# A change to a kernel

A Trainium2 kernel in Tile. Each change is traced through the code before it is run; then its result is given, and at the end why.

## The inputs

From the reference program:

~~~python
D_MODEL = 1024
BATCH = 1
SEQ = 1024
DEPTH = 1
CTX_LEN = 256
GRID_W = 64
D_RNN = 1024
N_LRU_BLOCKS = 16
LRU_BLOCK = D_RNN // N_LRU_BLOCKS
CONV_W = 4
LRU_C = 8.0
N_HEADS = 16
HEAD_DIM = 64
D_NA = N_HEADS * HEAD_DIM
WIN_R = 8
WIN_C = 16
QBLK_C = 16
KBLK_C = 32
ROPE_BASE = 10000.0
N_EXPERTS = 16
D_EXPERT = 2048
EC_CAPACITY = 2
IN_SIZES = (D_RNN, D_RNN, D_NA, D_NA, D_NA, D_MODEL, D_MODEL)
N_IN = sum(IN_SIZES)
EPS = 1e-6
NEG_INF = -1e30
kernel_name = 'hybrid_rglru_natten_ecmoe_dit_layer'
_drawn_inputs = setup_inputs
def setup_inputs(seed: int = 0) -> dict:
    key = jax.random.key(seed)
    ks = jax.random.split(key, 24)
    f32 = jnp.float32
    def nrm(k, shape, fan_in):
        return jax.random.normal(k, shape, f32) * (fan_in ** -0.5)
    def small(k, shape):
        return 0.02 * jax.random.normal(k, shape, f32)
    u = jax.random.uniform(ks[14], (DEPTH, 2, D_RNN), f32, minval=0.9, maxval=0.999)
    p = u ** (1.0 / LRU_C)
    lam = jnp.log(p) - jnp.log1p(-p)
    return {
        'x': jax.random.normal(ks[0], (BATCH, SEQ, D_MODEL), f32),
        'c': jax.random.normal(ks[1], (BATCH, D_MODEL), f32),
        'ctx': jax.random.normal(ks[2], (BATCH, CTX_LEN, D_MODEL), f32),
        'c_ctx': jax.random.normal(ks[3], (D_MODEL,), f32),
        'w_mod': nrm(ks[4], (DEPTH, D_MODEL, 6 * D_MODEL), D_MODEL),
        'b_mod': small(ks[5], (DEPTH, 6 * D_MODEL)),
        'w_in': nrm(ks[6], (DEPTH, D_MODEL, N_IN), D_MODEL),
        'b_in': small(ks[7], (DEPTH, N_IN)),
        'conv_w': nrm(ks[8], (DEPTH, CONV_W, D_RNN), CONV_W),
        'conv_b': small(ks[9], (DEPTH, D_RNN)),
        'lru_wa': nrm(ks[10], (DEPTH, 2, N_LRU_BLOCKS, LRU_BLOCK, LRU_BLOCK), LRU_BLOCK),
        'lru_ba': small(ks[11], (DEPTH, 2, D_RNN)),
        'lru_wi': nrm(ks[12], (DEPTH, 2, N_LRU_BLOCKS, LRU_BLOCK, LRU_BLOCK), LRU_BLOCK),
        'lru_bi': small(ks[13], (DEPTH, 2, D_RNN)),
        'lru_lambda': lam,
        'na_rpb': 0.1 * jax.random.normal(ks[15], (DEPTH, N_HEADS, 2 * WIN_R - 1, 2 * WIN_C - 1), f32),
        'w_proj_rnn': nrm(ks[16], (DEPTH, D_RNN, D_MODEL), D_RNN),
        'w_proj_na': nrm(ks[17], (DEPTH, D_NA, D_MODEL), D_NA),
        'w_out': nrm(ks[18], (DEPTH, D_MODEL, D_MODEL), D_MODEL),
        'w_router': nrm(ks[19], (DEPTH, D_MODEL, N_EXPERTS), D_MODEL),
        'w_exp_gate': nrm(ks[20], (DEPTH, N_EXPERTS, D_MODEL, D_EXPERT), D_MODEL),
        'w_exp_up': nrm(ks[21], (DEPTH, N_EXPERTS, D_MODEL, D_EXPERT), D_MODEL),
        'w_exp_down': nrm(ks[22], (DEPTH, N_EXPERTS, D_EXPERT, D_MODEL), D_EXPERT),
        'final_norm': 1.0 + small(ks[23], (D_MODEL,)),
    }
def setup_inputs(seed=0):
    import zlib
    import numpy as np
    out = dict(_drawn_inputs(seed))
    spreads = {}
    factors = {'lru_ba': 22.211, 'lru_bi': 8.0, 'na_rpb': 23.407, 'final_norm': 8.725}
    for name, (base, spread) in spreads.items():
        noise = np.random.default_rng([zlib.crc32(name.encode()), seed]).standard_normal(out[name].shape)
        drawn = base * np.exp(spread * noise) if base else spread * noise
        out[name] = __import__('jax').numpy.asarray(drawn.astype(out[name].dtype))
    for name, factor in factors.items():
        out[name] = (out[name] * factor).astype(out[name].dtype)
    return out
~~~

## The kernel

This version passes the check below. Parts that the changes do not touch are left out, as marked.

~~~python
from collections import deque
from itertools import chain, repeat
import numpy as np
import concourse.bacc as bacc
import concourse.bass as bass
import concourse.tile as tile
from concourse import mybir
from concourse.bass_utils import run_bass_kernel_spmd
from concourse.masks import make_identity
F32 = mybir.dt.float32
F32R = mybir.dt.float32r
I32 = mybir.dt.int32
# ... lines 13 to 43 left out
SKIP1, SKIP2 = 7, 7
# ... lines 45 to 52 left out
class Stream:
# ... lines 54 to 56 left out
        self.lo_engine, self.held = k.nc.vector, []
# ... lines 58 to 108 left out
        slot = self.pfree.popleft()
        hi = slot[0].tile([128, 2048], F32R, name=slot[1] + "h", tag=slot[1] + "h")
        lo = slot[0].tile([128, 2048], F32R, name=slot[1] + "l", tag=slot[1] + "l")
# ... lines 112 to 125 left out
        self.held = []
    def drop(self):
        later, self.held = self.held[1:], self.held[:1]
        self.release()
        self.held = later
# ... lines 131 to 143 left out
        hi, lo = self.take(hold, most)
        return hi.rearrange("p (k n) -> p k n", k=8), lo.rearrange("p (k n) -> p k n", k=8)
def weave(*gens):
    live = [[0.0, n, g] for n, g in enumerate(gens)]
    while live:
        live.sort(key=lambda e: (e[0], e[1]))
        e = live[0]
        try:
            e[0] = next(e[2])
        except StopIteration:
            live.remove(e)
class Kernel:
    def __init__(self, tc, I, out, dbg=None):
        self.tc, self.nc, self.I, self.out, self.dbg = tc, tc.nc, I, out, dbg or {}
# ... lines 158 to 213 left out
        I = self.I
# ... lines 215 to 266 left out
    def unit(self, out, hi, lo, c0, tok, n, step=None):
# ... lines 268 to 272 left out
    def stage_qkv(self):
        nc, I, S = self.nc, self.I, self.S
# ... lines 275 to 355 left out
        def later(g):
            for k in range(9):
                if k < 8:
                    turn(g, k, "pt")
                if k > 0:
                    fill(g, k - 1)
                yield
# ... lines 363 to 374 left out
        def modulate(i, copy):
            pm = ps.tile([4, 256], F32, name="pt", tag="pt", bufs=2)
            for k in range(8):
                if i in parts:
                    for n, part in enumerate(parts[i]):
# ... lines 380 to 384 left out
        def columns(i):
            a, h = i // 4, i % 4 // 2
            if h not in pcs:
                pcs[h] = ps.tile([128, 4, 2, 4], F32, name="pv", tag="pv", bufs=2)
# ... lines 389 to 421 left out
        units = [ps.tile([128, 512], F32, name="pq", tag="pq", bufs=4) for x in range(2)]
        def products(x, w, ks):
            hi, lo = w
            cs = slice((x % 2) * 128, (x % 2 + 1) * 128)
            for k in ks:
                self.mm3(units[x], hi[:, k, cs], lo[:, k, cs], self.xh[:, k, :512], self.xl[:, k, :512], k == 0, k == 7)
# ... lines 428 to 440 left out
        units += [ps.tile([128, 512], F32, name="pq", tag="pq", bufs=4) for x in range(2)]
# ... lines 442 to 480 left out
            load(1)
            for _ in range(IDLE):
                yield
            for g in range(4):
                acc = pl.tile([128, D], F32, name="macc", tag="macc", bufs=2)
                rows = []
                for n in range(2):
                    rows.append(pl.tile([1, 512], F32, name="mrow", tag="mrow", bufs=2))
                    nc.sync.dma_start(rows[n], I["bmod"][g:g + 1, n * 512:(n + 1) * 512])
                for i in range(4):
                    w = ws.popleft()
                    a = acc[:, i * 256:(i + 1) * 256]
                    nc.vector.tensor_scalar(a, w[:, 0:256], sil_c[:, 0:1], None, op0=ALU.mult)
                    for k in range(1, 8):
                        nc.vector.scalar_tensor_tensor(a, w[:, k * 256:(k + 1) * 256], sil_c[:, k:k + 1], a,
                                                       op0=ALU.mult, op1=ALU.add)
                        if k == 3:
                            yield
                    load(4 * g + i + 2)
                    yield
                for n in range(2):
                    ns = slice(n * 512, (n + 1) * 512)
                    r = rows[n]
                    pm = ps.tile([1, 512], F32, name="pt", tag="pt", bufs=2)
                    nc.tensor.matmul(pm, self.ones, acc[:, ns], start=True, stop=True)
                    nc.vector.tensor_add(r, r, pm)
                    if g == 0:
                        nc.vector.tensor_scalar(r, r, 0.5, None, op0=ALU.mult)
                    elif g == 2:
                        nc.vector.tensor_scalar(r, r, 1.0, None, op0=ALU.add)
                    nc.sync.dma_start(self.d_mod[g:g + 1, ns], r)
                    yield
        side = []
        def beside():
            for s in side:
                next(s, None)
        def evict(which, g, x, pm, n):
            r = p.tile([128, 512], F32, name="qr", tag=f"qr{x}", bufs=2)
            if which == "q":
                nc.scalar.activation(r[:, :n], pm[:, :n], AF.Identity, scale=0.125,
                                     bias=bq8[:, 2 * g + x:2 * g + x + 1])
            else:
                nc.scalar.activation(r[:, :n], pm[:, :n], AF.Identity, bias=self.pk("bk", 2 * g + x))
            return r
        def turned(which, g, a, b, tok, n):
            if tok < SEQ:
                cs, sn = cos[:, tok:tok + n], sin[:, tok:tok + n]
                t1 = p.tile([128, 512], F32, name="t1", tag="t1", bufs=2)
                t2 = p.tile([128, 512], F32, name="t2", tag="t2", bufs=2)
                nc.vector.tensor_mul(t1, a, cs)
                nc.gpsimd.tensor_mul(t2, b, sn)
                nc.vector.tensor_mul(a, a, sn)
                nc.gpsimd.tensor_mul(b, b, cs)
                nc.vector.tensor_sub(t1, t1, t2)
                nc.vector.tensor_add(b, a, b)
                a = t1
            dst = self.d_q if which == "q" else self.d_k
            out_parts(dst, g, 0, a, tok, n)
            out_parts(dst, g, 1, b, tok, n)
        def rotary(which, g, hi, lo, tok, n, steps=(None, None)):
            ab = []
            for x in range(2):
                pm = ps.tile([128, 512], F32, name="pq", tag="pq", bufs=4)
                self.unit(pm[:, :n], hi, lo, x * 128, tok, n, steps[x])
                ab.append(evict(which, g, x, pm, n))
                beside()
            turned(which, g, *ab, tok, n)
        def late(gen, skip):
            steps = chain(repeat(None, skip), gen)
            return lambda: next(steps, None)
        hat(1)
        for k in (4, 5):
            products(0, q, (k,))
            products(1, q, (k,))
            turn(0, k + 2, "pt")
            products(2, kw, (k,))
            products(3, kw, (k,))
            fill(0, k + 2)
        for t in range(8, 10):
            load_x(t, nc.gpsimd)
# ... lines 561 to 569 stand in the diff
                products(x, w, (k,))
                next(more, None)
            units[x] = evict("qk"[x // 2], 0, x % 2, units[x], 512)
        for g in range(4):
            if g == 0:
                hi, lo = kw
                rotary("q", 0, *q, 512, 512, (lambda: next(more, None),) * 2)
# ... lines 577 to 583 stand in the diff
                nc.gpsimd.dma_start(bv, raw(I["bv"], 0, [[0, 128], [1, D]]))
                side = [mod_rows()]
                rotary("k", 0, hi, lo, 1024, 256)
            else:
                hi, lo = S.take8()
                for tok in (0, 512):
                    rotary("q", g, hi, lo, tok, 512)
                hi, lo = S.take8()
                for tok, n in ((0, 512), (512, 512), (1024, 256)):
                    rotary("k", g, hi, lo, tok, n)
            hi, lo = S.take8()
            for t2 in range(5):
                pm = ps.tile([128, 2, 256], F32, name="pv", tag=("pv", "pt")[t2 % 2], bufs=2)
                for u in range(2):
                    t = 2 * t2 + u
                    for k in range(8):
                        xs = slice(t * 128, (t + 1) * 128)
                        self.mm3(pm[:, u, :], self.xh[:, k, xs], self.xl[:, k, xs], hi[:, k, :], lo[:, k, :],
                                 k == 0, k == 7)
                o = pl.tile([128, 2, 256], F32, name="vo", tag="vo", bufs=4)
                nc.vector.tensor_add(o, pm, bv[:, None, g * 256:(g + 1) * 256].to_broadcast([128, 2, 256]))
                nc.sync.dma_start(raw(self.d_v, 2 * t2 * 128 * D + g * 256, [[D, 128], [128 * D, 2], [1, 256]]), o)
                beside()
        for s in side:
            for _ in s:
                pass
        cps.__exit__(None, None, None)
        cpl.__exit__(None, None, None)
        cp.__exit__(None, None, None)
    def softplus_neg(self, pool):
        nc = self.nc
        lam = self.pk("lam")
        n = 16
        t = pool.tile([128, NT], F32, name="xc", tag="xc", bufs=1)
        a, e, z, z2, acc = (t[:, i * n:(i + 1) * n] for i in range(5))
        nc.vector.tensor_scalar(a, lam, -1.0, None, op0=ALU.mult)
        nc.vector.tensor_tensor(a, a, lam, op=ALU.max)
        nc.scalar.activation(e, a, AF.Exp, scale=-1.0)
        nc.vector.tensor_scalar(z, e, 2.0, None, op0=ALU.add)
        nc.vector.reciprocal(z, z)
        nc.vector.tensor_mul(z, z, e)
        nc.vector.tensor_mul(z2, z, z)
        nc.vector.memset(acc, 1.0 / 17)
        for m in (15, 13, 11, 9, 7, 5, 3, 1):
            nc.vector.tensor_mul(acc, acc, z2)
            nc.vector.tensor_scalar(acc, acc, 1.0 / m, None, op0=ALU.add)
        nc.vector.tensor_mul(acc, acc, z)
        nc.vector.tensor_scalar(a, lam, -1.0, 0.0, op0=ALU.mult, op1=ALU.max)
        nc.vector.scalar_tensor_tensor(acc, acc, 2.0, a, op0=ALU.mult, op1=ALU.add)
        cneg = self.const.tile([128, n], F32, name="cneg")
        cpos = self.const.tile([128, n], F32, name="cpos")
        nc.vector.tensor_scalar(cneg, acc, -4.0, None, op0=ALU.mult)
        nc.vector.tensor_scalar(cpos, acc, 4.0, None, op0=ALU.mult)
        return cneg, cpos
    def stage_lru(self):
        nc, I, S = self.nc, self.I, self.S
        tgp, ctg = self.open_("tgp", side="right", bufs=1)
        last, clast = self.open_("lru3", side="right", bufs=1)
        p, cp = self.open_("lru2", side="right", bufs=1)
        first, cfirst = self.open_("lru1", side="right", bufs=1)
        ps, cps = self.open_("psl", bufs=1, space=PSUM)
        cneg, cpos = self.softplus_neg(first)
        for a, b in (("lba", "lbi"), ("bgr", "bgn")):
            v = self.par[:, _cols[a][0]:_cols[b][1]]
            nc.vector.tensor_scalar(v, v, 0.5, None, op0=ALU.mult)
        lwr = [(last, first)[i].tile([128, 4, 128], F32, name=f"lwr{i}") for i in range(2)]
        for t in lwr:
            nc.gpsimd.memset(t, 0.0)
        lat, ctx = slice(CTX, NT), slice(0, CTX)
        T = {}
        def proj():
            done, ntg = 0.0, 0
            def both():
                hi, lo = S.take()
                return hi.rearrange("p (k n) -> p k n", k=8), lo.rearrange("p (k n) -> p k n", k=8)
            def inputs(j):
                nonlocal done
                assert j == 0 or ("conv", j - 1) in T
                lw = lwr[j % 2]
                for b in range(2):
# ... lines 664 to 710 left out
            for kind, j in LRU_ORDER:
                yield from (inputs(j) if kind == "in" else gates(j))
# ... lines 713 to 730 left out
        def chain():
# ... lines 732 to 734 left out
            for j in range(9):
                if j == 8:
                    yield from tail(7, hsum, done, step)
# ... lines 738 to 767 left out
                for d in range(2):
# ... lines 769 to 772 left out
                    for i, o in enumerate((tr, ti)):
# ... lines 774 to 813 left out
        cfirst.__exit__(None, None, None)
        cp.__exit__(None, None, None)
        clast.__exit__(None, None, None)
        ctg.__exit__(None, None, None)
        self.c_xn.__exit__(None, None, None)
    def stage_attn(self):
        nc, I, S = self.nc, self.I, self.S
        self.hip2, self.c_hip2 = self.open_("hip2", side="right", bufs=1)
        p, cp = self.open_("attn", side="right", bufs=1)
        po, cpo = self.open_("attno", side="right", bufs=1)
        pk, cpk = self.open_("attnk", side="right", bufs=1)
        pb, cpb = self.open_("attnb", side="right", bufs=1)
        pl, cpl = self.open_("attnl", side="right", bufs=1)
        ps, cps = self.open_("psa", bufs=1, space=PSUM)
        L = {}
        def load_head(h):
            if h >= HEADS:
                return
            pool = pl if h % 4 < 2 else pk
            q = pool.tile([128, SEQ], F32R, name="q", tag="q", bufs=2)
            nc.sync.dma_start(q.bitcast(F32), self.d_q[h].bitcast(F32))
            ks = []
            for part in range(2):
                t = pool.tile([128, NT], F32R, name=f"k{part}", tag=f"k{part}", bufs=2)
                nc.sync.dma_start(t.bitcast(F32), self.d_k[h, part].bitcast(F32))
                ks.append(t)
            L["h", h] = (q, ks)
        def load_v(h):
            if h < HEADS:
                v = (po if h % 4 else pb).tile([128, 10, 128], F32, name="v", tag="v")
                nc.sync.dma_start(v, raw(self.d_v, (h // 2) * 128, [[D, 128], [128 * D, 10], [1, 128]]))
                L["v", h // 2] = v
        def load_bias(h):
            if h < HEADS:
                b = (pb if h % 4 < 2 else po).tile([128, BCOLS], F32, name="bias", tag=f"bias{h % 4}")
                nc.sync.dma_start(b, self.I["bias"][h])
                L["b", h] = b
        def keys(s):
            if s == 0:
                return 256, 0, 512, ((256, 0, 256), (512, SEQ, 256)), (0, 1, 8, 9)
            if s == 7:
                return 256, 896, 512, ((256, SEQ, 256), (512, 6 * 128, 256)), (8, 9, 6, 7)
            return 256, 256, 640, ((256, SEQ, 256), (512, (s - 1) * 128, 384)), (8, 9, s - 1, s, s + 1)
        units = [(pr, s, i) for pr in range(8) for s in range(8) for i in range(2)]
        state = {}
        def score(n):
            pr, s, i = units[n]
            h = 2 * pr + i
            q, ks = L["h", h]
            b = L["b", h]
            c0, b0, w, segs, tiles = keys(s)
            sp = ps.tile([128, 1024], F32, name="sp", tag="sp", bufs=2)
            for a, k0, m in segs:
                for part in range(2):
                    nc.tensor.matmul(sp[:, a:a + m], q[:, s * 128:(s + 1) * 128], ks[part][:, k0:k0 + m],
                                     start=part == 0, stop=part == 1)
            e = p.tile([128, 640], F32, name="e", tag="e", bufs=5)
            mx = p.tile([128, 4], F32, name="mx", tag="mx", bufs=6)
            nc.vector.tensor_tensor_reduce(e[:, :w], sp[:, c0:c0 + w], b[:, b0:b0 + w], 1.0, -3.0e38,
                                           op0=ALU.add, op1=ALU.max, accum_out=mx[:, 0:1])
            nc.vector.tensor_scalar(mx[:, 1:2], mx[:, 0:1], -1.0, None, op0=ALU.mult)
            state[n] = [e, mx]
        def expo(n):
            w = keys(units[n][1])[2]
            e, mx = state[n]
            nc.scalar.activation(e[:, :w], e[:, :w], AF.Exp, bias=mx[:, 1:2], accum_out=mx[:, 2:3])
        def scale(n):
            pr, s, i = units[n]
            w = keys(s)[2]
            e, mx = state[n]
            nc.vector.reciprocal(mx[:, 3:4], mx[:, 2:3])
            nc.vector.tensor_scalar(e[:, :w], e[:, :w], mx[:, 3:4], None, op0=ALU.mult)
        def turn(n):
            pr, s, i = units[n]
            w = keys(s)[2]
            e, mx = state[n]
            pt = ps.tile([128, 640], F32, name="pt", tag="pt", bufs=1)
            for c in range(w // 128):
                nc.tensor.transpose(pt[:, c * 128:(c + 1) * 128], e[:, c * 128:(c + 1) * 128], self.ident)
            et = p.tile([128, 640], F32, name="et", tag="et", bufs=5)
# ... lines 894 to 913 stand in the diff
                lo = po.tile([128, 512], F32R, name="yol", tag="yol", bufs=1)
                nc.vector.tensor_sub(lo, pv, hi)
                for d, t in zip(self.d_yn, (hi, lo)):
                    nc.gpsimd.dma_start(d[pr, :, (s // 4) * 512:(s // 4 + 1) * 512].bitcast(F32), t.bitcast(F32))
        def attend():
            load_head(0)
            load_head(1)
            load_bias(0)
            load_bias(1)
            load_v(0)
            N = len(units)
            for n in range(N + 6):
                if n < N:
                    h = units[n][0] * 2 + 2
                    if n % 16 == 2:
                        load_head(h)
                    if n % 16 == 4:
                        load_bias(h)
                        load_bias(h + 1)
                    if n % 16 == 6:
                        load_head(h + 1)
                    if n % 16 == 8:
                        load_v(h)
                    if n == N - 10:
                        cpl.__exit__(None, None, None)
                        cpb.__exit__(None, None, None)
                        self.ring2, self.c_ring2 = self.open_("ring2", bufs=1)
                    if n == N - 1:
                        self.yn = {0: self.fetch_y(0)}
                    score(n)
                yield n
                if 0 <= n - BEHIND < N:
                    turn(n - BEHIND)
                if 0 <= n - 5 < N:
                    values(n - 5)
                if n < N:
                    expo(n)
                if 0 <= n - 1 < N:
                    scale(n - 1)
        def project():
            def fetch(hf):
                ys = []
                for part, d in zip("hl", self.d_yr):
                    ys.append(self.halves(part))
                    for i, t in enumerate(ys[-1]):
                        nc.sync.dma_start(t.bitcast(F32), raw(d.bitcast(F32), i * 4 * 128 * SEQ + hf * 512,
                                                              [[SEQ, 128], [128 * SEQ, 4], [1, 512]]))
                return ys
            tgs = {}
            def fetch_gate(hf, j):
                if hf < 2:
                    tgs[hf, j] = p.tile([128, 512], F32, name="tgl", tag="tgl", bufs=2)
                    nc.sync.dma_start(tgs[hf, j], self.d_tgr[j, :, hf * 512:(hf + 1) * 512])
            fetch_gate(0, 0)
            yh, yl = fetch(0)
            for hf in range(2):
                cs = slice(hf * 512, (hf + 1) * 512)
                for i in range(4):
                    hi, lo = S.take8(most=0)
                    more = S.split_by(4)
                    for x in range(2):
                        j = 2 * i + x
                        xs = slice(x * 128, (x + 1) * 128)
                        tg = tgs.pop((hf, j))
                        fetch_gate(hf + (j + 1) // 8, (j + 1) % 8)
                        pm = ps.tile([128, 512], F32, name="pr", tag="pr", bufs=1)
                        for k in range(8):
                            yield
                            self.mm3(pm, hi[:, k, xs], lo[:, k, xs], yh[k // 4][:, k % 4], yl[k // 4][:, k % 4],
                                     k == 0, k == 7)
                            if k % 4 == 2:
                                next(more, None)
                        m = po.tile([128, 512], F32, name="m1", tag="m1", bufs=2)
                        nc.vector.scalar_tensor_tensor(m, tg, 1.0, pm, op0=ALU.add, op1=ALU.mult)
                        nc.gpsimd.dma_start(self.d_m1[j, :, cs], m)
                    for _ in more:
                        pass
                if hf == 0:
                    yh, yl = fetch(1)
                yield
        count, products = 0, project()
        for n in attend():
            if n == 0:
                next(products)
            due = min(64, (n - P0) * 64 // P1) + max(0, min(64, (n - P2) * 64 // P3))
# ... lines 999 to 1004 stand in the diff
        cpk.__exit__(None, None, None)
        cpo.__exit__(None, None, None)
        cp.__exit__(None, None, None)
    def fetch_y(self, hf):
        ys = [], []
        for i in range(2):
            for part, (d, y) in enumerate(zip(self.d_yn, ys)):
                name = f"ring2{2 * i + part}"
                t = self.ring2.tile([128, 2048], F32R, name=name, tag=name).rearrange("p (k n) -> p k n", k=4)
                self.nc.sync.dma_start(t.bitcast(F32), raw(d.bitcast(F32), i * 4 * 128 * SEQ + hf * 512,
                                                           [[SEQ, 128], [128 * SEQ, 4], [1, 512]]))
                y.append(t)
        return ys
    def stage_merge(self):
        nc, I, S = self.nc, self.I, self.S
        self.sel, self.c_sel = self.open_("select", side="right", bufs=1)
        rt, self.c_route = self.open_("route", side="right", bufs=1)
        self.rt = rt
        p, cp = self.open_("merge", bufs=1)
        mix, c_mix = self.open_("mix", side="right", bufs=1)
        ps, cps = self.open_("psm", bufs=1, space=PSUM)
        wr = self.par[:, _cols["wr"][0]:_cols["wr"][1]].rearrange("p (k e) -> p k e", k=8)
        room = self.sel.tile([128, 2048], F32, name="sel")
        def some(n):
            some.at += n
            return room[:, some.at - n:some.at]
        some.at = 0
        aff = some(128).rearrange("p (s e) -> p s e", s=8)
        self.An = p.tile([16, SEQ], F32, name="An")
        self.one = some(128)
        nc.gpsimd.memset(self.one, 1.0)
        xts, rstds, rows = {}, {}, {}
        ss = some(16).rearrange("p (s i) -> p s i", s=8)
        S.part_slots(self.hip2, "x0", "x1")
        nc.scalar.preload_act_table_set("natural_log_exp_and_others")
        wide = rt.tile([128, 512], F32, name="wide", tag="wide")
        nc.gpsimd.dma_start(wide[:, :256].rearrange("p (i n) -> p i n", i=2), I["tiles"])
        tiles = some(128).bitcast(BF16).rearrange("p (i n) -> p i n", i=2)
        nc.gpsimd.tensor_copy(tiles.rearrange("p i n -> p (i n)"), wide[:, :256])
        mr = p.tile([128, 512], F32, name="r", tag="r", bufs=2)[:16, :128]
        nc.gpsimd.dma_start(mr, raw(self.d_mod, D, [[128, 16], [1, 128]]))
        wr2 = p.tile([128, 8, 16], F32, name="wr2")
        cst = some(16)
        self.mod2 = mc = self.pk("convw")[:, :16]
        wsh = some(16)
        def router(step):
            pt = ps.tile([128, 16], F32, name="pa", tag="pa", bufs=1)
            if step == 0:
                nc.tensor.transpose(pt, mr, self.ident[:16, :16])
                nc.vector.tensor_copy(mc, pt)
                nc.vector.tensor_mul(wr2, wr, mc[:, 0:8, None].to_broadcast([128, 8, 16]))
                nc.vector.tensor_reduce(wsh, wr2.rearrange("p k e -> p e k"), axis=AX.X, op=ALU.add)
                nc.vector.tensor_mul(wr2, wr, mc[:, 8:16, None].to_broadcast([128, 8, 16]))
            else:
                nc.tensor.matmul(pt, self.one, wsh, start=True, stop=True)
                nc.vector.tensor_copy(cst, pt)
        def load_x(s, eng):
            xts[s] = p.tile([128, D + 16], F32, name="xt", tag="xt", bufs=4)
            eng.dma_start(xts[s][:, :D], I["x"][s])
        def load_row():
            rows["g1"] = p.tile([128, D], F32, name="row_g1")
            nc.scalar.dma_start(rows["g1"], raw(self.d_mod, 0, [[0, 128], [1, D]]))
        def add_up(s, i2, pm, eng):
            ns = slice(i2 * 512, (i2 + 1) * 512)
            r = p.tile([128, 512], F32, name="r", tag="r", bufs=2)
            nc.vector.tensor_mul(r, pm, rows["g1"][:, ns])
            given("dve", 0.7 + 0.7 * (eng is nc.vector))
            eng.tensor_add(xts[s][:, ns], xts[s][:, ns], r)
        def squares(s, i2):
            junk = p.tile([128, 512], BF16, name="junk", tag="junk", bufs=1)
            nc.scalar.activation(junk, xts[s][:, i2 * 512:(i2 + 1) * 512], AF.Square, scale=D ** -0.5,
                                 accum_out=ss[:, s, i2:i2 + 1])
            if i2 == 1:
                nc.scalar.dma_start(self.strip(self.d_acc, s), xts[s][:, :D])
        def roots(s, n):
            v, y, t = (p.tile([128, n], F32, name=f"rs{i}", tag=f"rs{i}_{n}", bufs=2) for i in range(3))
            nc.vector.scalar_tensor_tensor(v, ss[:, s:s + n, 0], EPS, ss[:, s:s + n, 1], op0=ALU.add, op1=ALU.add)
            nc.scalar.activation(t, v, AF.Ln)
            nc.scalar.activation(y, t, AF.Exp, scale=-0.5)
            roots2[s] = (n, v, y, t)
# ... lines 1085 to 1101 left out
            pt = ps.tile([128, 4, 128], F32, name="pt", tag="pt", bufs=2)
# ... lines 1103 to 1163 left out
        def ordered(x, y, ds):
            for n, d in enumerate(ds):
# ... lines 1166 to 1170 left out
        def merged(out, a, b, tmp):
            nc.vector.tensor_tensor(out, a, b[:, ::-1], op=ALU.max)
            yield 0.3
            yield from ordered(out, tmp, (64, 32, 16, 8, 4, 2, 1))
# ... lines 1175 to 1183 left out
        def sorted_pair(s, out):
            half = halves.pop(s)
            yield from top(both[:, :64], half[:, :64], 64)
# ... lines 1187 to 1200 left out
            yield from ordered(out, both, (32, 16, 8, 4, 2, 1))
        def select():
# ... lines 1203 to 1211 left out
            yield from top(w[1], w[0], CAP)
# ... lines 1213 to 1224 left out
            yield from merged(w[0], lists[0], lists[1], w[1])
            yield from merged(w[0], lists[2], lists[3], lists[0])
            yield from merged(w[0], w[1], lists[0], lists[1])
            while 5 not in ready:
                yield LAG
            yield from sorted_pair(4, pair)
            ready.add("pair")
            yield from merged(w[0], pair[:, :128], pair[:, 128:], lists[0])
            yield from merged(w[0], lists[0], lists[1], lists[2])
# ... lines 1234 to 1240 left out
        def steps():
            while work["dve"] < work["pe"] + AHEAD:
                r = next(chosen, LAG)
# ... lines 1244 to 1249 left out
        def later(n, f, *a):
            todo.setdefault(now[0] + n, []).append((f, a))
# ... lines 1252 to 1265 left out
        def mixed(hf, n, hi, lo, x, mh, ml):
# ... lines 1267 to 1286 left out
            if hf == 1 and j < 7:
                later(1, parts, m1, j, mh, ml)
# ... lines 1289 to 1294 left out
        def product(pm, i, t, hi, lo, mh, ml, ks=range(8)):
# ... lines 1296 to 1301 left out
        for hf in range(2):
# ... lines 1303 to 1322 left out
            if hf == 0:
                for i in range(4):
                    hi, lo = S.take8(most=0)
                    for t in range(4):
# ... lines 1327 to 1334 left out
                        if i % 2 == 1:
                            add_up(t, i // 2, pms[t], nc.gpsimd)
                            later(2, squares, t, i // 2)
# ... lines 1338 to 1346 left out
                later(2, roots, 0, 4)
                later(3, roots_b, 0)
                for s in range(4):
                    for i2 in range(2):
                        later(s + 1, turn_x, s, i2)
                        later(s + 2, logits, s, i2)
                    later(s + 3, softmax, s)
                    later(s + 4, softmax_b, s)
                    later(s + 6, turn_an, s)
                    later(3 * s + 5, normed, s)
                    later(3 * s + 5, store, s)
                    later(3 * s + 9, load_x, s + 4, nc.sync)
                later(7, ready.add, 3)
        S.slots(self.ring2, *(f"ring2{i}" for i in range(4)))
        ws = []
        for t in range(4):
            s = 4 + t
            for i in range(4):
# ... lines 1365 to 1381 left out
                if i % 2 == 1:
                    add_up(s, i // 2, pm, nc.vector if i == 3 else nc.gpsimd)
                    if t < 3 or i == 1:
                        later(1, squares, s, i // 2)
                        later(1 if i == 3 else 2, turn_x, s, i // 2)
                if i == 3:
                    later(0 if t == 3 else 1, logits, s, 0)
                    if t < 3:
                        later(1, roots, s, 1)
                        later(2, logits, s, 1)
                        later(2, roots_b, s)
                        later(3, softmax, s)
                        later(3, softmax_b, s)
                        if s == 5:
                            later(A1, turn, 4)
                            later(A2, turn_b, 4)
                            later(A2, ready.add, s)
                        later(5, turn_an, s)
                        later(6, normed, s)
                        later(6, store, s)
                tick(last=t == 3 and i == 3)
        def between(n):
            for _ in range(n):
                next(chosen, None)
# ... lines 1406 to 1429 left out
        while "pair" not in ready:
            next(chosen)
# ... lines 1432 to 1440 left out
        self.places(ps, some, tau, tiles, lists[1], w[1], pair[:, :128], pair[:, 128:])
# ... lines 1442 to 1463 left out
    def places(self, ps, some, tau, tiles, gt, w, eq, v):
# ... lines 1465 to 1471 left out
        nc.tensor.matmul(pc, tiles[:, 1], cnt_b, start=True, stop=False)
        nc.tensor.matmul(pc[:, 1:2], tiles[:, 0], cnt_b[:, 0:1], start=False, stop=True)
# ... lines 1474 to 1484 left out
    def stage_experts(self):
        nc, I, S, rt = self.nc, self.I, self.S, self.rt
# ... lines 1487 to 1502 left out
            pl = ps.tile([128, 2], F32, name="pt", tag="pt", bufs=2)
# ... lines 1504 to 1529 left out
                pt = ps.tile([128, 4, 128], F32, name="pt", tag="pt", bufs=2)
# ... lines 1531 to 1554 left out
        for e in range(NEXP):
# ... lines 1556 to 1560 left out
                pt = ps.tile([128, 4, 128], F32, name="pt", tag="pt", bufs=2)
# ... lines 1562 to 1611 left out
            if e == NEXP - 1:
                break
# ... lines 1614 to 1640 left out
    def stage_final(self, p, po, gate, g2):
# ... lines 1642 to 1645 left out
        def squares(i):
            rows = [self.mine] if i == 4 else [self.tails[i][:, a] for a in range(2)]
            n = len(rows)
            for a, x in enumerate(rows):
# ... lines 1650 to 1694 left out
def body(tc, I, out, dbg=None):
# ... lines 1696 to 1742 left out
def prep(x, c, ctx, c_ctx, w_mod, b_mod, w_in, b_in, conv_w, conv_b, lru_wa, lru_ba, lru_wi, lru_bi, lru_lambda,
# ... lines 1744 to 1747 left out
    off = {n: i * D for i, n in enumerate(("yg", "xr", "q", "k", "v", "gr", "gn"))}
    qc, kc = _qk_columns(off["q"]), _qk_columns(off["k"])
    qkv = []
# ... lines 1751 to 1776 left out
    same = p[:, None] % 16 == p[None, :] % 16
    tiles = np.stack([same, same & (p[:, None] // 16 < p[None, :] // 16)], 1).astype(np.float32)
    return {
        "tiles": tiles, "x": np.ascontiguousarray(A(x)[0].reshape(16, 8, 8, D).transpose(1, 0, 2, 3)).reshape(8, 128, D), "ctx": A(ctx)[0], "pk": packed,
# ... lines 1781 to 1793 left out
    I = {n: nc.dram_tensor(n, a.shape, mybir.dt.from_np(a.dtype), kind="ExternalInput").ap() for n, a in ins.items()}
# ... lines 1795 to 1799 left out
~~~

## The check

Each version is built for the chip and then run in the instruction-level simulator with its race detector on. The run must end, and the outputs must be finite and agree with the reference within bounds. A version can fail by a data race, a semaphore race, a deadlock, NaN or inf, wrong values, a read of memory that it has not written, or a refusal by the build. The simulator fills memory that was never written with NaN and refuses most reads of bytes that still belong to an earlier tile. Tile gives a tile its slot at its first write; tiles of one tag take their slots in the order in which the code first writes them, while other ready work may be reordered; a deadlock over slots is found when the kernel is built.

## Change 1, to the kernel above

~~~diff
--- before.py
+++ after.py
@@ -561,9 +561,12 @@
         def rest():
             yield from later(1)
             hat(2)
-            for x in (0, 2):
-                turned("qk"[x // 2], 0, units[x], units[x + 1], 0, 512)
-                yield
+            yield
+            turned("q", 0, units[0], units[1], 0, 512)
+            yield
+            yield from later(2)
+            turned("k", 0, units[2], units[3], 0, 512)
+            yield
         more = rest()
         for x, w in ((0, q), (1, q), (2, kw), (3, kw)):
             for k in (6, 7):
@@ -577,7 +580,7 @@
                 S.drop()
                 S.load()
                 S.split(1)
-                rotary("k", 0, hi, lo, 512, 512, (late(later(2), SKIP2),) * 2)
+                rotary("k", 0, hi, lo, 512, 512, (lambda: next(more, None),) * 2)
                 cst.__exit__(None, None, None)
                 pl, cpl = self.open_("qkvl", bufs=1)
                 bv = pl.tile([128, D], F32, name="bv")
@@ -894,20 +897,22 @@
             nc.scalar.copy(et[:, :w], pt[:, :w])
             state[n] = et
         def values(n):
-            if n % 2 == 0:
+            if n % 4 < 3:
                 return
             pr, s, i = units[n]
-            if s % 4 == 0:
+            if s % 4 == 1:
                 L["pv"] = ps.tile([128, 512], F32, name="pv", tag="pv", bufs=1)
             pv = L["pv"]
             v = L["v", pr]
-            tiles = keys(s)[4]
-            for c, t in enumerate(tiles):
-                for j in range(2):
-                    nc.tensor.matmul(pv[j * 64:(j + 1) * 64, (s % 4) * 128:(s % 4 + 1) * 128],
-                                     v[:, t, j * 64:(j + 1) * 64], state[n - 1 + j][:, c * 128:(c + 1) * 128],
-                                     start=c == 0, stop=c == len(tiles) - 1)
-            del state[n - 1], state[n]
+            for s_ in (s - 1, s):
+                m = n - 3 + 2 * (s_ - s + 1)
+                tiles = keys(s_)[4]
+                for c, t in enumerate(tiles):
+                    for j in range(2):
+                        nc.tensor.matmul(pv[j * 64:(j + 1) * 64, (s_ % 4) * 128:(s_ % 4 + 1) * 128],
+                                         v[:, t, j * 64:(j + 1) * 64], state[m + j][:, c * 128:(c + 1) * 128],
+                                         start=c == 0, stop=c == len(tiles) - 1)
+                del state[m], state[m + 1]
             if s % 4 == 3:
                 hi = po.tile([128, 512], F32R, name="yoh", tag="yoh", bufs=1)
                 nc.scalar.copy(hi, pv)
@@ -999,6 +1004,8 @@
             while count < due:
                 next(products, None)
                 count += 1
+                if count % 8 == 0:
+                    break
         for _ in products:
             pass
         cps.__exit__(None, None, None)
~~~

### Trace

1. The hunks, in order.
 - `rest()`: after `later(1)` and `hat(2)` there is an added `yield`; then `turned("q", ...)`, `yield`, all of `later(2)`, and `turned("k", ...)`. This touches `units[0..3]` (tags `qr0`, `qr1`, bufs 2), PSUM tag `pt`, and `xh`/`xl` for group 2.
 - `rotary("k", 0, hi, lo, 512, 512, ...)`: its step becomes `next(more, None)` in place of `late(later(2), SKIP2)`.
 - `values(n)`: runs only when `n % 4 == 3`, handles two `s` values per call, and creates `pv` at `s % 4 == 1`. It touches `state`, tag `et` (bufs 5) and tag `pv` (bufs 1).
 - The products loop: breaks when `count % 8 == 0`.

2. How many times is `more` advanced, and where? The loop `for x, w in ((0, q), ...)` advances it 2 x 4 = 8 times, which runs `later(1)` for k = 0 to 7, so up to `fill(1, 6)`. Advance 9 is the first step inside `rotary("q", 0, *q, 512, 512, ...)` and runs `fill(1, 7)`, exactly as before. Advance 10 runs `hat(2)`, 11 runs `turned("q")`, 12 to 20 run `later(2)` with k = 0 to 8, 21 runs `turned("k")`, and 22 ends the generator.

3. Are there enough steps? The body of `unit` is left out. The old `late(later(2), SKIP2)` spends 7 empty steps and then needs 9 for `fill(2, 7)`, and it had only the steps of one rotary. Since the old code read all of group 2 in `rotary("k", 0, hi, lo, 1024, 256)` and passed, one rotary gives at least 16 steps. Advances 9 to 24 therefore fall in the q rotary if each of its two units gives 8, and any remainder would be taken by the k rotary. Group 2 is complete before `rotary("k", ..., 1024, 256)` reads it.

4. Do `units[2]` and `units[3]` exist as SBUF tiles at advance 21? `units[x] = evict(...)` runs for all four x before the q rotary starts, so each name is a `qr` tile by then and no longer the PSUM tile. The generator reads the list at run time. It is not re-entered either: `turned` calls no step and no `beside`.

5. Could holding the k tiles longer lock up `qr`? `qr0` holds `units[0]` and `units[2]`; `qr1` holds `units[1]` and `units[3]`. The q rotary's evict for x = 0 comes after its first unit, and needs `units[0]` free. Its last use, in `turned("q")`, is issued at advance 11, inside the first unit (9 to 16). The x = 1 evict needs `units[1]`, also used last at 11. The k rotary's evicts need `units[2]` and `units[3]`, used last at advance 21, before the q rotary's own `turned`. Every release depends only on work issued earlier, and `t1`/`t2` are still written as q, k, q, k.

6. Does the earlier `later(2)` meet memory that is not ready or already gone? `load_x(8)` and `load_x(9)` are issued before `rest` starts, and `hat(2)` at advance 10 precedes the first `turn(2, 0, "pt")` at 12. `cst.__exit__` still comes after both rotaries. The `pt` tiles stay short-lived, and the later `pt` users in `mod_rows` start only after `side = [mod_rows()]`. The bodies of `hat`, `turn` and `fill` are left out; their order among themselves is unchanged.

7. Indices in `values`. A unit is n = 16pr + 2s + i, so n % 4 == 3 means s odd, i = 1.
 - n = 3: s = 1; `s_` = 0 gives m = 3 - 3 + 0 = 0, `s_` = 1 gives m = 2. These are units (0,0), (0,1), then (1,0), (1,1).
 - n = 7: s = 3; m = 4 and 6, and `pv` is then drained by `s % 4 == 3`.
 - n = 71: pr = 4, s = 3; m = 68 and 70, units 64 + 4 and 64 + 6, correct.
 - n = 127: s = 7; m = 124 (s 6) and 126 (s 7).
 `pv` is created at s = 1 and 5, and column blocks 0,1 then 2,3 fill all 512 columns before `copy(hi, pv)`. `keys(s_)` gives four tiles for s 0 and 7 and five otherwise, which matches the written width of that unit's `et`.

8. Are the accumulation groups intact? For each `s_`, j = 0 writes partitions 0 to 63 and j = 1 writes 64 to 127: different quadrants. The Trainium skill's PSUM page says a first matmul clears bits, not data, over the bank in the quadrants written. Block `s_` ends with `stop` before the next block's `start`, so an open sum is never cleared. One [128, 512] fp32 tile is 2 KiB, one bank. The drain reads it on ScalarE and VectorE through tracked tile accesses.

9. Can `et` with five buffers deadlock, now that four tiles are held for one call? In iteration 8, `turn(8 - BEHIND)` is issued before `values(3)`; BEHIND is left out. If it is 4, the live tiles are 0 to 4, which fit. If it is 3, `et` 5 must wait for `et` 0, freed by `values(3)`, later in code order. Does `values(3)` need `et` 5? It reads `et` 0 to 3, `v` and `pv`; none depends on `et` 5. If BEHIND is 2, turn 6 would also wait for the single `pt`, behind the copy of 5. The matmuls of `values(3)` are still ready and may be placed ahead of those transposes, if nothing in the kernel fixes the order on their engine. There is no cycle in the dependences.

10. Does `state` hold the right kind of object? `score` stores a pair and `turn` replaces it by `et`. `values(n - 5)` reads units up to n - 5. The old code already read unit n - 5 itself there, so BEHIND is at most 5 and all four units are turned. Each entry is deleted once.

11. Do later reads shift against pool exits? At n = 118 `cpl` and `cpb` exit; pair 6 finishes with values(111) at iteration 116, and 111 % 4 = 3. Pair 7's `v` is in `po`, because h = 14 and 14 % 4 = 2. At n = 127 `fetch_y(0)` reads tokens 0 to 511; the last write is values(119) at iteration 124. Both are issued in time. The loop reaches n = 133, so values(127) at 132 runs.

12. Can the break lose work? On reaching a multiple of 8 the loop stops for that n and resumes at the next; the order of yields from `products` is untouched. `for _ in products` drains whatever remains before `cps` exits. `project` uses none of the pools closed at 118, so lagging does it no harm.

13. Weighing: no step produced a race, a stale read or a wrong index. The riskiest new access is the `et` copy that may wait for `values`, closed by `state[m + j]` naming only the four earlier units. Second is the later `turned("k")`, closed by advance 21 preceding the k evicts. The residual doubt is the hidden BEHIND and the hidden bodies. The forecast is a pass.

Verdict before the run: it passes the check (chance of passing: 84 in 100).

### Result

The version passed the check.

## Why change 1 passed

A near version deadlocked:

~~~text
DeadlockException: Deadlock detected!
Tile qr_721 (needed by I-722, InstActivation from kernel.py::520) is waiting for a slot of tag 'qr0' of pool 'qkv' (bufs=2); all of that tag's slots are held by qr_557, qr_609.
Tile pt_737 (needed by I-738, InstMatmult from kernel.py::331) is waiting for a slot of tag 'pt' (without tag= or offset=, a tile's tag is its name) of pool 'psq' (bufs=2); all of that tag's slots are held by pt_714, pt_727.
If the tiles on a line above must be live at the same time, raise bufs= for their tag or give some of them another tag.
  line 1802, in kernel: with tile.TileContext(nc) as tc:
~~~

From that version to this one:

~~~diff
--- before.py
+++ after.py
@@ -563,8 +563,9 @@
             hat(2)
             yield
+            turned("q", 0, units[0], units[1], 0, 512)
+            yield
             yield from later(2)
-            for x in (0, 2):
-                turned("qk"[x // 2], 0, units[x], units[x + 1], 0, 512)
-                yield
+            turned("k", 0, units[2], units[3], 0, 512)
+            yield
         more = rest()
         for x, w in ((0, q), (1, q), (2, kw), (3, kw)):
~~~

The riskiest place is `qr0`, with `bufs=2`: `units[0]` and `units[2]` fill it, and the q rotary's first `evict` needs a third tile. This version puts `turned("q", 0, units[0], units[1], 0, 512)` right after `hat(2)`'s `yield`, at advance 11 of `more`. That is before `later(2)` (advances 12 to 20). So the last use of `units[0]` is issued before that evict, provided a unit takes more than two steps; the trace's inference of eight fits, though `unit` is not printed.

In the near version `later(2)` took advances 11 to 19 and both `turned` calls followed at 20 and 21, after the evict. The message agrees: `qr_721` waits for `qr0`, held by `qr_557` and `qr_609`, which are likely `units[0]` and `units[2]`. `pt_737` waits too, behind `pt_714` and `pt_727`; the numbers fit the evict falling between `turn` tiles, inside `later(2)`. What kept the later `turned` from being scheduled first is not named; the message lists the pt tiles as stalled too, perhaps because their fills were queued behind the waiting activation.

The safe rule drawn from the message and code is to issue a slot's last reader before the tile that takes it over. The kernel before the change ran `turned` for q at advance 10.

On a chip. No chip run of this version is shown, and a pass in the simulator leaves that open.

The trace in hindsight. Step 5 decided it: `units[0]` is last used at advance 11, "inside the first unit (9 to 16)", and the near run shows the fault when that moves to 20. Step 9 rests on the unprinted `BEHIND`, and its argument that later `values(3)` work may go ahead is a guess: the near version stalled with the release later in the code. The pass settles that this `et` order builds, not why. Steps 3 and 6 rest on unprinted `unit`, `hat`, `turn` and `fill`; step 12 on the unprinted `halves`. Step 13 ranks the k call second and leaves out the q call, the line that mattered.

To carry over. When a generator interleaved with a loop is reordered, count its advances and check that the last use of the oldest tile in a full tag is issued before the code that takes that tag's next slot.
